# A change to a kernel

A Trainium2 kernel in raw Bass. Each change is traced through the code before it is run; then its result is given, and at the end why.

## The inputs

From the reference program:

~~~python
D_MODEL = 2048
BATCH = 1
SEQ = 256
DEPTH = 1
DEC_BATCH = 8
DEC_SEQ = 1
PAST_LEN = 2048
PAGE_SIZE = 128
CONV_WIDTH = D_MODEL // 2
RET_WIDTH = D_MODEL - CONV_WIDTH
RET_HEADS = 8
RET_HEAD_DIM = RET_WIDTH // RET_HEADS
CONV_K = 3
RET_CHUNK = 128
ROPE_BASE = 10000.0
IN_WIDTH = 3 * CONV_WIDTH + 4 * RET_WIDTH
PEER_HEADS = 8
PEER_NKEYS = 128
PEER_N = PEER_NKEYS * PEER_NKEYS
PEER_QDIM = 256
PEER_HALF = PEER_QDIM // 2
PEER_TOPK = 16
PEER_TOKEN_BLOCK = 128
EPS = 1e-6
GN_EPS = 1e-5
kernel_name = "hymba_conv_retention_peer_step"
_drawn_inputs = setup_inputs
def setup_inputs(seed: int = 0) -> dict:
    key = jax.random.key(seed)
    ks = jax.random.split(key, 16)
    f32 = jnp.float32
    nrm = lambda k, s, sc: jax.random.normal(k, s, f32) * sc
    return {
        'x_prompt': nrm(ks[0], (BATCH, SEQ, D_MODEL), 1.0),
        'x_sample': nrm(ks[1], (DEC_BATCH, DEC_SEQ, D_MODEL), 1.0),
        'state_conv': nrm(ks[2], (DEPTH, DEC_BATCH, CONV_K - 1, CONV_WIDTH), 1.0),
        'state_ret': nrm(ks[3], (DEPTH, DEC_BATCH, RET_HEADS, RET_HEAD_DIM, RET_HEAD_DIM), 1.0),
        'norm_mix_g': 1.0 + nrm(ks[4], (DEPTH, D_MODEL), 0.02),
        'w_in': nrm(ks[5], (DEPTH, D_MODEL, IN_WIDTH), D_MODEL ** -0.5),
        'conv_w': nrm(ks[6], (DEPTH, CONV_K, CONV_WIDTH), CONV_K ** -0.5),
        'ret_gn_g': 1.0 + nrm(ks[7], (DEPTH, RET_WIDTH), 0.02),
        'ret_gn_b': nrm(ks[8], (DEPTH, RET_WIDTH), 0.02),
        'w_out': nrm(ks[9], (DEPTH, D_MODEL, D_MODEL), D_MODEL ** -0.5),
        'norm_ffn_g': 1.0 + nrm(ks[10], (DEPTH, D_MODEL), 0.02),
        'peer_w_q': nrm(ks[11], (DEPTH, D_MODEL, PEER_HEADS * PEER_QDIM), D_MODEL ** -0.5),
        'peer_sub_keys': nrm(ks[12], (DEPTH, PEER_HEADS, 2, PEER_NKEYS, PEER_HALF), PEER_HALF ** -0.5),
        'peer_u': nrm(ks[13], (DEPTH, PEER_N, D_MODEL), D_MODEL ** -0.5),
        'peer_v': nrm(ks[14], (DEPTH, PEER_N, D_MODEL), PEER_HEADS ** -0.5),
        'norm_final_g': 1.0 + nrm(ks[15], (D_MODEL,), 0.02),
    }
def setup_inputs(seed=0):
    import zlib
    import numpy as np
    out = dict(_drawn_inputs(seed))
    spreads = {}
    factors = {'ret_gn_g': 11.877, 'ret_gn_b': 12.096, 'norm_final_g': 20.664, 'norm_ffn_g': 12.939}
    for name, (base, spread) in spreads.items():
        noise = np.random.default_rng([zlib.crc32(name.encode()), seed]).standard_normal(out[name].shape)
        drawn = base * np.exp(spread * noise) if base else spread * noise
        out[name] = __import__('jax').numpy.asarray(drawn.astype(out[name].dtype))
    for name, factor in factors.items():
        out[name] = (out[name] * factor).astype(out[name].dtype)
    return out
~~~

## The kernel

This version passes the check below. Parts that the changes do not touch are left out, as marked.

~~~python
from contextlib import ExitStack, contextmanager
import numpy as np
import concourse.bass as bass
from concourse import mybir
F32 = mybir.dt.float32
F32R = mybir.dt.float32r
U32 = mybir.dt.uint32
BF16 = mybir.dt.bfloat16
ALU = mybir.AluOpType
ACT = mybir.ActivationFunctionType
AX = mybir.AxisListType
P = 128
D = 2048
NPROMPT, NSAMPLE = 256, 8
T = NPROMPT + NSAMPLE
CH = D // P
HEADS = 8
HD = 128
PAST = 2048
NK, TOPK = 128, 16
SETS = 2 * HEADS
PICKS = HEADS * TOPK
EPS, GN_EPS = 1e-6, 1e-5
HALF = 8
HCOLS = HALF * P
RING = 4
BANKS = 4
GROUP = 8
GROUPS = NK // GROUP
QUARTER = 32
GQ = QUARTER // GROUP
QUARTERS = NK // QUARTER
# ... lines 33 to 40 stand in the diff
W_Q = W_OUT + T_OUT
W_U0 = W_Q + T_Q
W_MAIN = W_U0 + GROUP
# ... lines 44 to 52 stand in the diff
ROW_STARTS = [sum(ROW_LENGTHS[:a]) for a in range(TOPK)]
TOK = ((0, 128), (128, 128), (256, 8))
ROWS = ((P, slice(0, 2)), (NSAMPLE, slice(2, 3)))
CHUNK_ORDER = [HEADS * part + h for h in range(HEADS) for part in (5, 4, 3, 6)] + \
              [HEADS * part + j for j in range(HEADS) for part in (2, 1, 0)]
CONSTS = {}
def layout_consts():
    at = 0
# ... lines 61 to 72 left out
        at, n = CONSTS[name]
# ... lines 74 to 77 left out
    half = HD // 2
# ... lines 79 to 101 left out
        self.eng, self.sem, self.base, self.k = eng, sem, 0, 0
    def did(self, ins):
        ins.then_inc(self.sem, 1)
        self.k += 1
    def wait(self):
        self.eng.wait_ge(self.sem, self.base + self.k)
    @contextmanager
    def fori(self, lo, hi, per):
        base, k = self.base, self.k
        with self.eng.Fori(lo, hi) as i:
            self.base, self.k = base + k + (i - lo) * per, 0
            yield i
            assert self.k == per, f"{self.k} chained instructions in the loop's body, not {per}"
        self.base, self.k = base, k + (hi - lo) * per
def build(nc, halves, xT, conv_state, ret_state, norm_mix, conv_w, gn_g, gn_b, norm_ffn, keysT, norm_fin,
          consts, out_yT, out_conv, out_pret, out_sret):
    with ExitStack() as ctx:
        def sb(name, shape, dt=F32, scope=ctx):
            return scope.enter_context(nc.sbuf_tensor(name, shape, dt))
        def sem(name):
            return ctx.enter_context(nc.semaphore(name))
        raw = sb("raw", [P, RING, HALF, P])
        whi = sb("whi", [P, RING, HALF, P], F32R)
        wlo = sb("wlo", [P, RING, HALF, P], F32R)
        xhi = sb("xhi", [P, CH, T], F32R)
        xlo = sb("xlo", [P, CH, T], F32R)
# ... lines 128 to 137 left out
        pair = sb("pair", [P, 2, T])
# ... lines 139 to 166 left out
        us = sb("us", [P, 3, NSAMPLE], F32, mix)
        sconv = sb("sconv", [P, HEADS, 2, NSAMPLE], F32, mix)
# ... lines 169 to 176 stand in the diff
        gated1 = sb("gated1", [P, 2, PARTS, GB, QUARTER], BF16)
        onehot2 = sb("onehot2", [P, 2, GB, P], BF16)
        def carver(region):
            at = [0]
            def carve(*shape):
                n = int(np.prod(shape))
                at[0] += n
                assert at[0] <= QUARTER * T
                names = " ".join("abcd"[:len(shape)])
# ... lines 186 to 192 stand in the diff
        sc2 = carve(2, NK)
        best4 = carve(2, 4, TOPK)
        idx4 = carve(2, 4, TOPK).bitcast(U32)
        sval = carve(2, HEADS, 2, TOPK)
        sidx = carve(2, HEADS, 2, TOPK)
        cand1 = carve(2, NCAND)
        cand2 = carve(2, NCAND)
        pval = carve(2, TOPK)
        ppos = carve(2, TOPK).bitcast(U32)
        idle = carve(1)
        rows_sb = carve(2, TOPK)
        samp = carve(HEADS, 2, NK)
        packed = carve(2, NK)
# ... lines 206 to 212 stand in the diff
        marks = carve(SETS * TOPK * TOPK // 2).bitcast(BF16)
        marked = carve(SETS * TOPK * TOPK // 2).bitcast(BF16)
        twin = carve(SETS * TOPK).bitcast(BF16).rearrange("p (m d) -> p m d", d=2)
        row_of = carve(SETS, TOPK)
        keys1 = carve(SETS * TOPK // 2).bitcast(BF16)
        keys2 = carve(SETS * TOPK // 2).bitcast(BF16)
# ... lines 219 to 228 left out
        pickv, pick1, pick2 = (picks[:, n] for n in range(3))
        pgate = carve(3, HEADS, TOPK)
# ... lines 231 to 233 left out
        bank = [ctx.enter_context(nc.psum_tensor(f"bank{b}", [P, 512], F32)) for b in range(8)]
        ones, ident, iota = (keep[:, CONSTS[n][0]:sum(CONSTS[n])] for n in ("ones", "ident", "iota"))
# ... lines 236 to 238 left out
        raw_full = [sem(f"raw_full{s}") for s in range(RING)]
        hi_done = sem("hi_done")
        lo_done = sem("lo_done")
        half_used = sem("half_used")
        bank_free = [sem(f"bank_free{b}") for b in range(BANKS)]
# ... lines 244 to 270 left out
        q_ready = sem("q_ready")
        sc_done = sem("sc_done")
        sc_ready = sem("sc_ready")
        top_done = sem("top_done")
# ... lines 275 to 277 left out
        gate_shift = sem("gate_shift")
        gate_exp = sem("gate_exp")
        picks_ready = sem("picks_ready")
        picks_turned = sem("picks_turned")
# ... lines 282 to 287 stand in the diff
        conv_stored = sem("conv_stored")
        dve_step = sem("dve_step")
        block = ctx.enter_context(nc.Block())
        def steps_of(h):
            if not isinstance(h, int):
                return True, True, True
# ... lines 294 to 299 stand in the diff
            for c in range(4):
# ... lines 301 to 310 stand in the diff
            sp.wait_ge(stored, 4 * 16)
            sp.wait_ge(conv_stored, 16)
            sp.wait_ge(st_stored, 32 * HEADS)
# ... lines 314 to 349 left out
        def _(act):
# ... lines 351 to 356 left out
            def ahead(r, k):
                hi_half(r, 2 * k + 2)
                hi_half(r, 2 * k + 3)
# ... lines 360 to 440 left out
            def scores_out(j, b):
# ... lines 442 to 445 left out
                nc.scalar.copy(samp_sets[0:NSAMPLE, bass.ds(j, 1)],
                               bank[4 + b][0:NSAMPLE, 2 * NK:3 * NK].unsqueeze(1)).then_inc(sc_ready, 1)
            r0 = W_Q // 2
            act.wait_ge(keys_in, 32)
            def query_tiles(i):
                for k in range(4):
                    ahead(r0 + i * 2, k)
                    tile_done(r0 + i * 2, k)
                    first = isinstance(i, int) and i == 0
                    if not (first and k < 2):
                        act.wait_ge(sc_done, i * 4 + k - 1)
                    nc.scalar.copy(qs[:, k % 2], bank[k][:, 0:T]).then_inc(q_ready, 1)
                    if not (first and k == 0):
                        scores_out(i * 4 + k - 1, (k - 1) % 2)
            query_tiles(0)
# ... lines 461 to 506 stand in the diff
        def _(pe):
            def half(r, off, out, mh, ml, start, stop, waits=()):
                s = off % RING
                pe.wait_ge(lo_done, RING * r + off + 1)
                for c in range(HALF):
                    for sem_, need in (waits[c] if c in waits else ()):
                        pe.wait_ge(sem_, need)
                    nc.tensor.matmul(out, whi[:, s, c], mh[c], start=start and c == 0, stop=False)
                    nc.tensor.matmul(out, whi[:, s, c], ml[c], start=False, stop=False)
                    mm = nc.tensor.matmul(out, wlo[:, s, c], mh[c], start=False, stop=stop and c == HALF - 1)
                mm.then_inc(half_used, 1)
# ... lines 518 to 521 left out
            def tile(r, k, o4, off, hi_, lo_, waits=({}, {}), between=None):
                out_free(o4, off)
                b = bank[off % BANKS][:, 0:T]
                half(r, 2 * k, b, [hi_[:, c, :] for c in range(HALF)], [lo_[:, c, :] for c in range(HALF)],
                     True, False, waits[0])
                if between:
                    between()
                half(r, 2 * k + 1, b, [hi_[:, HALF + c, :] for c in range(HALF)],
                     [lo_[:, HALF + c, :] for c in range(HALF)], False, True, waits[1])
# ... lines 531 to 627 left out
            def query_tiles(i):
                first = isinstance(i, int) and i == 0
                for k in range(4):
                    w = norm_waits(CH // 2) if first and k == 0 else ({}, {})
                    if first:
                        pe.wait_ge(x1_ready, CH - BANKS + k + 1)
                    else:
                        pe.wait_ge(q_ready, i * 4 + k - 3)
# ... lines 636 to 643 left out
                    half(r, 2 * k + 1, b, [xhi[:, HALF + c, :] for c in range(HALF)],
                         [xlo[:, HALF + c, :] for c in range(HALF)], False, True, w[1])
            query_tiles(0)
# ... lines 647 to 667 stand in the diff
                    pe.wait_ge(gb_out, n - 1)
                for t in range(GB):
                    o = bank[4 + e][:, t * QUARTER:(t + 1) * QUARTER]
                    for part in range(PARTS):
# ... lines 672 to 714 stand in the diff
            v = nc.vector
            ch = Chain(dve, dve_step)
            def lo_half(r, off):
                s = off % RING
                dve.wait_ge(hi_done, RING * r + off + 1)
                v.tensor_tensor(wlo[:, s], raw[:, s], whi[:, s].bitcast(F32), ALU.subtract).then_inc(lo_done, 1)
            def ahead(r, k):
                lo_half(r, 2 * k + 2)
                lo_half(r, 2 * k + 3)
            def tile_done(r, k):
                dve.wait_ge(half_used, RING * r + 2 * k + 2)
# ... lines 726 to 856 left out
            with ch.fori(0, HEADS // 4, 4 * 7) as i:
                r, o4 = W_CONV // 2 + i * 6, W_CONV // BANKS + i * 3
                for j in range(4):
# ... lines 860 to 887 left out
                    ch.wait()
                    v.tensor_tensor(yv[:], yv[:], bank[bb][:, 0:T], ALU.mult).then_inc(bank_free[bb], 1)
                    dve.wait_ge(bank_free[bb], o4 + (3 * j + 2) // BANKS + 1)
                    split_y(HEADS + c)
            with dve.Fori(0, CH // 4) as i:
                for k in range(4):
# ... lines 894 to 897 left out
                    v.tensor_tensor(c, bank[k][:, 0:T].unsqueeze(1), c, ALU.add).then_inc(x1_ready, 1)
            mean_square(1.0 / D, EPS, bank[7][:, 0:T], [(sq_used, 2 * CH)])
            reciprocal_root(HEADS + 2)
            normalise(1)
# ... lines 902 to 908 stand in the diff
                ch.did(last)
                hold()
                for t in every:
# ... lines 912 to 917 stand in the diff
                ch.did(last)
                hold()
# ... lines 920 to 933 stand in the diff
                for t in range(2):
# ... lines 935 to 937 left out
                    last = v.tensor_copy(sidx[:, t, heads], i4)
# ... lines 939 to 946 left out
                        keep_sets(i - 1)
# ... lines 948 to 957 stand in the diff
                for a0, na, nb in RECTS:
                    shape = middle + [na, nb]
                    k = len(middle)
                    place = (slice(None),) * k
                    o = out[place + (slice(at, at + na * nb),)]
                    o = o.rearrange("p (a b) -> p a b", a=na) if k == 1 else o.rearrange("p h (a b) -> p h a b", a=na)
                    last = v.tensor_tensor(o, first[place + (slice(a0, a0 + na),)].unsqueeze(k + 1).to_broadcast(shape),
                                           second[place + (slice(0, nb),)].unsqueeze(k).to_broadcast(shape), ALU.add)
                    at += na * nb
                return last
            def compare(n, m, with_, op):
                shape = [n, m * TOPK, TOPK // 2, 2]
                return v.tensor_tensor(marks[0:n, 0:m * TOPK * TOPK].rearrange("p (q a d) -> p q a d", a=TOPK // 2, d=2),
# ... lines 971 to 984 stand in the diff
                    return x.rearrange("p m k -> p (m k)").unsqueeze(2).to_broadcast([n, m * TOPK, 2])
                v.tensor_copy(lists(keys1)[:, :, 0:1], ids1[:, :, 0:1])
                v.tensor_tensor(lists(keys1)[:, :, 1:], ids1[:, :, 1:], ids1[:, :, :TOPK - 1], ALU.subtract)
                v.tensor_copy(lists(keys2), ids2)
                ch.did(v.tensor_copy(twin[0:n, 0:m * TOPK], pairs(places)))
# ... lines 990 to 1040 stand in the diff
                nt = t.stop - t.start
# ... lines 1042 to 1050 stand in the diff
            ch.did(last)
            ch.wait()
            for n, t in ROWS:
                last = v.reciprocal(precip[0:n, t], ptotal[0:n, t])
            ch.did(last)
            ch.wait()
            for n, t in ROWS:
                nt = t.stop - t.start
# ... lines 1059 to 1064 stand in the diff
            v.tensor_copy(i1T[:], twice(bank[4][:, 0:T]))
            v.tensor_copy(i2T[:], twice(bank[5][:, 0:T]))
            ch.did(v.tensor_copy(gate_parts[:, 0], twice(bank[6][:, 0:T])))
            ch.wait()
            ch.did(v.tensor_tensor(gate_rest[:, 0], bank[6][:, 0:T], gate_parts[:, 0, :, 0], ALU.subtract))
            ch.wait()
            ch.did(v.tensor_copy(gate_parts[:, 1], twice(gate_rest[:, 0])))
            ch.wait()
            ch.did(v.tensor_tensor(gate_parts[:, 2], twice(gate_rest[:, 0]), gate_parts[:, 1], ALU.subtract))
            ch.wait()
            def batch_in(q, n, b, e):
                first = isinstance(n, int) and n == 0
                if not (isinstance(n, int) and n < 2):
                    dve.wait_ge(gb_used, n - 1)
# ... lines 1079 to 1087 left out
                ch.wait()
                shape = [P, GB, QUARTER // 2, 2]
                for part in range(PARTS):
                    last = v.tensor_tensor(gated1[:, e, part].rearrange("p t (a d) -> p t a d", d=2),
                                           onehot1[:].rearrange("p t (a d) -> p t a d", d=2),
# ... lines 1093 to 1119 stand in the diff
                v.tensor_tensor(acc[:, j, :], bank[off % BANKS][:, 0:T], acc[:, j, :], ALU.add)\
                    .then_inc(bank_free[off % BANKS], 1)
# ... lines 1122 to 1151 stand in the diff
                for j in (2 * k, 2 * k + 1):
                    add_out(r, k, j, j)
            mean_square(1.0 / D, EPS, bank[7][:, 0:T], [(sq_used, 3 * CH)])
            reciprocal_root(HEADS + 3)
            for b in range(4):
                for c in range(4 * b, 4 * b + 4):
                    last = v.scalar_tensor_tensor(out=acc[:, c, :], in0=acc[:, c, :], scalar=gains[:, 2, c:c + 1],
                                                  in1=rstd, op0=ALU.mult, op1=ALU.mult)
                last.then_inc(y_out, 1)
# ... lines 1161 to 1174 left out
    halves = np.empty((2 * TILES, P, HALF, P), f)
# ... lines 1176 to 1184 left out
        at = W_MAIN + g * TILES_ROUND
# ... lines 1186 to 1219 left out
~~~

## The check

Each version is built for the chip and then run in the instruction-level simulator with its race detector on. The run must end, and the outputs must be finite and agree with the reference within bounds. A version can fail by a data race, a semaphore race, a deadlock, NaN or inf, wrong values, a read of memory that it has not written, or a refusal by the build. The simulator fills memory that was never written with NaN and refuses most reads of bytes that still belong to an earlier tile. The race detector takes semaphore waits and drains, with what follows from them, as order. Queue order serves between TensorE's matmuls and transposes, except in the row-tile case below; on another engine it does not order a compute instruction's write after an earlier compute instruction's read, whatever the distance. It also counts as data races, when nothing orders them, two engines on one PSUM bank and 32-partition quadrant, reads included; two matmuls from different row tiles of one tiling mode into one bank and quadrant; and two Pool instructions in which different Q7 cores both read or both write the same 16 partitions, the cores being counted from each operand's start partition. A wait on an engine's compute instruction covers its earlier compute instructions. Most reads of SBUF or PSUM bytes last written under another tensor's name are refused, padding included.

## Change 1, to the kernel above

~~~diff
--- before.py
+++ after.py
@@ -33,8 +33,13 @@
 GB = 11
 BATCHES = T // GB
 BSLOTS = (1, 4, 6, 9, 12, 14)
+MORE_SLOTS = (1, 3, 5, 7, 9, 11, 13, 14)
+LATE_SLOTS = (9, 10, 11, 12, 13, 14)
+SHORT_SLOTS = (1, 2, 3, 4, 5, 6)
 PARTS = 3
-assert BATCHES == GQ * len(BSLOTS)
+LEAD = 2 * GQ
+assert BATCHES == GQ * len(BSLOTS) == GQ * len(SHORT_SLOTS) == (GQ - 1) * len(MORE_SLOTS)
+assert BATCHES == len(LATE_SLOTS) + (GQ - 1) * len(SHORT_SLOTS)
 T_HEADS, T_CONV, T_OUT, T_Q = 4 * HEADS, 3 * HEADS, CH, SETS
 W_CONV = T_HEADS
 W_OUT = W_CONV + T_CONV
@@ -44,9 +49,16 @@
 TILES_ROUND = 2 * GROUP
 TILES = W_MAIN + (GROUPS - 1) * TILES_ROUND + GROUP
 OUTS_ROUND = GROUP + CH
+C_LEAD = W_U0
+C_MAIN = C_LEAD + LEAD * GROUP
+C_TAIL = C_MAIN + LEAD * TILES_ROUND
+assert C_TAIL + (GROUPS - LEAD) * GROUP == TILES
 FREED_U0 = (T_HEADS + T_CONV) // BANKS
-FREED_MAIN = FREED_U0 + GROUP // BANKS
+FREED_MAIN = FREED_U0 + LEAD * GROUP // BANKS
+FREED_TAIL = FREED_MAIN + LEAD * OUTS_ROUND // BANKS
 CONST_LOADS = 8
+EXP_AT = 15
+TURN_AT = 27
 RECTS = ((0, 1, 16), (1, 3, 8), (4, 4, 3), (8, 8, 1))
 NCAND = sum(na * nb for _, na, nb in RECTS)
 ROW_LENGTHS = [nb for _, na, nb in RECTS for _ in range(na)]
@@ -169,8 +181,10 @@
         conv_out = sb("conv_out", [P, HEADS, 2 + 2 * NSAMPLE], F32, mix)
         yv = sb("yv", [P, T], F32, mix)
         mix.close()
-        gates = sb("gates", [P, 2, QUARTER, T])
-        gel = sb("gel", [P, GROUP, T])
+        hid = sb("hid", [P, 2 * QUARTER, T])
+        scope = ExitStack()
+        route_mem = sb("route_mem", [P, QUARTER * T], F32, scope)
+        scope.close()
         wexp_hi = sb("wexp_hi", [P, GROUP, T], F32R)
         wexp_lo = sb("wexp_lo", [P, GROUP, T], F32R)
         onehot1 = sb("onehot1", [P, GB, QUARTER], BF16)
@@ -186,7 +200,7 @@
                 return region[:, at[0] - n:at[0]].rearrange(f"p ({names}) -> p {names}",
                                                             **dict(zip("abcd", shape)))
             return carve
-        carve = carver(gates[:, 1].rearrange("p a t -> p (a t)"))
+        carve = carver(hid[:, QUARTER:2 * QUARTER].rearrange("p a t -> p (a t)"))
         keys_sb = carve(SETS, NK)
         qs = carve(2, T)
         sc = carve(2, 2, NK)
@@ -206,7 +220,7 @@
         packed2 = carve(2, NK)
         pshift = carve(3, HEADS, TOPK)
         pexp = carve(3, HEADS, TOPK)
-        carve = carver(gates[:, 0].rearrange("p a t -> p (a t)"))
+        carve = carver(route_mem[:])
         cand = carve(2, HEADS, NCAND)
         places = carve(2, HEADS, TOPK)
         rows16 = carve(TOPK).bitcast(BF16).rearrange("p (n a) -> p n a", n=2)
@@ -282,6 +296,7 @@
         gb_ready = sem("gb_ready")
         gb_used = sem("gb_used")
         gb_out = sem("gb_out")
+        wh_ready = sem("wh_ready")
         w_ready = sem("w_ready")
         y_out = sem("y_out")
         stored = sem("stored")
@@ -294,6 +309,17 @@
             return h < HEADS, 1 <= h <= HEADS, h >= 2
         def tokens_of(b):
             return bass.ds(b * GB, GB)
+        def slot_of(g, k):
+            return bass.ds((g % LEAD) * GROUP + k, 1)
+        def expanded(buf):
+            if buf is None:
+                return wexp_hi, wexp_lo
+            return xhi[:, buf * GROUP:(buf + 1) * GROUP], xlo[:, buf * GROUP:(buf + 1) * GROUP]
+        def u_tile(g):
+            return W_U0 if isinstance(g, int) and g == 0 else W_MAIN + (g - 1) * TILES_ROUND
+        def v_tile(g):
+            last = isinstance(g, int) and g == GROUPS - 1
+            return W_MAIN + g * TILES_ROUND + (0 if last else GROUP)
         @block.sync
         def _(sp):
             sp.dma_start(keep[:], consts[:, 0:KEEP]).then_inc(keep_in, 16)
@@ -301,10 +327,28 @@
                 sp.dma_start(acc[:, 4 * c:4 * c + 4, :], xT[:, 4 * c:4 * c + 4, :]).then_inc(x_in[c], 16)
             for s in range(RING):
                 sp.dma_start(raw[:, s], halves[s]).then_inc(raw_full[s], 16)
-            with sp.Fori(1, 2 * TILES // RING) as r:
+            def fetch(n, at):
                 for s in range(RING):
-                    sp.wait_ge(lo_done, r * RING + s - (RING - 1))
-                    sp.dma_start(raw[:, s], halves[r * RING + s]).then_inc(raw_full[s], 16)
+                    sp.wait_ge(lo_done, n + s - (RING - 1))
+                    sp.dma_start(raw[:, s], halves[at + s]).then_inc(raw_full[s], 16)
+            turns = 2 * GROUP // RING
+            with sp.Fori(1, 2 * (C_LEAD + GROUP) // RING) as r:
+                fetch(r * RING, r * RING)
+            with sp.Fori(1, LEAD) as g:
+                for i in range(turns):
+                    fetch(2 * (C_LEAD + g * GROUP) + i * RING, 2 * u_tile(g) + i * RING)
+            with sp.Fori(0, LEAD) as g:
+                n = 2 * (C_MAIN + g * TILES_ROUND)
+                for i in range(turns):
+                    fetch(n + i * RING, 2 * u_tile(g + LEAD) + i * RING)
+                for i in range(turns):
+                    fetch(n + 2 * GROUP + i * RING, 2 * v_tile(g) + i * RING)
+            with sp.Fori(LEAD, GROUPS - 1) as g:
+                for i in range(turns):
+                    fetch(2 * (C_TAIL + (g - LEAD) * GROUP) + i * RING, 2 * v_tile(g) + i * RING)
+            g = GROUPS - 1
+            for i in range(turns):
+                fetch(2 * (C_TAIL + (g - LEAD) * GROUP) + i * RING, 2 * v_tile(g) + i * RING)
             for c in range(4):
                 sp.wait_ge(y_out, c + 1)
                 sp.dma_start(out_yT[:, 4 * c:4 * c + 4, :], acc[:, 4 * c:4 * c + 4, :]).then_inc(stored, 16)
@@ -461,46 +505,63 @@
             with act.Fori(1, SETS // 4) as i:
                 query_tiles(i)
             scores_out(SETS - 1, (SETS - 1) % 2)
-            def gelu_out(r, k, w_need):
+            def gelu_out(r, k, g):
                 tile_done(r, k)
-                if w_need is not None:
-                    act.wait_ge(w_ready, w_need)
                 b = k % BANKS
-                nc.scalar.activation(gel[:, k], bank[b][:, 0:T], ACT.Gelu).then_inc(bank_free[b], 1)
-            for k in range(GROUP):
-                ahead(W_U0 // 2, k)
-                gelu_out(W_U0 // 2, k, None)
-            act.wait_ge(gate_shift, 1)
-            nc.scalar.activation(pexp[:, 0:2], pshift[:, 0:2], ACT.Exp)
-            nc.scalar.activation(pexp[0:NSAMPLE, 2], pshift[0:NSAMPLE, 2], ACT.Exp).then_inc(gate_exp, 1)
-            def batch_out(q, n, b, even):
-                act.wait_ge(gb_used, n + 1)
-                src = bank[4 + even][:, 0:GB * QUARTER].rearrange("p (t a) -> p a t", t=GB)
-                nc.scalar.copy(gates[:, q % 2, :, tokens_of(b)], src).then_inc(gb_out, 1)
-            with act.Fori(0, BATCHES // 2) as i:
-                for e in range(2):
-                    batch_out(0, i * 2 + e, i * 2 + e, e)
-            def rounds(q, g, rr, build):
-                r = W_MAIN // 2 + g * (TILES_ROUND // 2)
+                nc.scalar.activation(hid[:, slot_of(g, k)], bank[b][:, 0:T].unsqueeze(1), ACT.Gelu)\
+                    .then_inc(bank_free[b], 1)
+            for g in range(GQ):
+                for k in range(GROUP):
+                    r = (C_LEAD + g * GROUP) // 2
+                    ahead(r, k)
+                    if g * GROUP + k == EXP_AT:
+                        act.wait_ge(gate_shift, 1)
+                        nc.scalar.activation(pexp[:, 0:2], pshift[:, 0:2], ACT.Exp)
+                        nc.scalar.activation(pexp[0:NSAMPLE, 2], pshift[0:NSAMPLE, 2], ACT.Exp).then_inc(gate_exp, 1)
+                    gelu_out(r, k, g)
+            act.wait_ge(picks_turned, 1)
+            with act.Fori(GQ, LEAD) as g:
+                for k in range(GROUP):
+                    r = C_LEAD // 2 + g * (GROUP // 2)
+                    ahead(r, k)
+                    gelu_out(r, k, g)
+            def weigh_hi(g, k, q, freed, buf):
+                if k == 0:
+                    act.wait_ge(half_used, freed)
+                    act.wait_ge(gb_out, (q + 1) * BATCHES)
+                nc.scalar.copy(expanded(buf)[0][:, k:k + 1], hid[:, slot_of(g, k)]).then_inc(wh_ready, 1)
+            def rounds(g, q, after):
+                r = C_MAIN // 2 + g * (TILES_ROUND // 2)
                 for k in range(TILES_ROUND):
                     ahead(r, k)
+                    if k < GROUP:
+                        weigh_hi(g, k, q, RING * r, None)
+                    elif after:
+                        weigh_hi(g + 1, k - GROUP, q + 1, RING * r + 2 * GROUP, 0)
                     if 0 < k <= GROUP:
-                        gelu_out(r, k - 1, g * GROUP + k)
-                    if build and k - 1 in BSLOTS:
-                        slot = BSLOTS.index(k - 1)
-                        b = rr * len(BSLOTS) + slot
-                        batch_out(q + 1, (q + 1) * BATCHES + b, b, slot % 2)
-            with act.Fori(0, QUARTERS - 1) as q:
-                with act.Fori(0, GQ) as rr:
-                    rounds(q, q * GQ + rr, rr, True)
-            with act.Fori(0, GQ - 1) as rr:
-                rounds(QUARTERS - 1, (QUARTERS - 1) * GQ + rr, rr, False)
-            r = W_MAIN // 2 + (GROUPS - 1) * (TILES_ROUND // 2)
+                        act.wait_ge(w_ready, g * GROUP + k)
+                        gelu_out(r, k - 1, g + LEAD)
+            def v_round(g, q, buf):
+                r = C_TAIL // 2 + (g - LEAD) * (GROUP // 2)
+                for k in range(GROUP):
+                    ahead(r, k)
+                    weigh_hi(g + 1, k, q, RING * r, 1 - buf)
+            with act.Fori(0, GQ) as g:
+                rounds(g, 0, False)
+            with act.Fori(GQ, LEAD - 1) as g:
+                rounds(g, 1, False)
+            rounds(LEAD - 1, 1, True)
+            for g in range(LEAD, LEAD + GQ - 1):
+                v_round(g, 2, g % 2)
+            with act.Fori(0, GQ // 2) as i:
+                for e in range(2):
+                    v_round(LEAD + GQ - 1 + i * 2 + e, 3, 1 - e)
+            r = C_TAIL // 2 + (GROUPS - 1 - LEAD) * (GROUP // 2)
             for c in range(CH):
                 if c % 2 == 0 and c // 2 < GROUP - 1:
                     ahead(r, c // 2)
                 act.wait_ge(bank_free[c % BANKS],
-                            FREED_MAIN + (GROUPS - 1) * (OUTS_ROUND // BANKS) + c // BANKS + 1)
+                            FREED_TAIL + (GROUPS - 1 - LEAD) * (CH // BANKS) + c // BANKS + 1)
                 squares_of(c, 2 * CH + c, acc[:, c, :])
             root(HEADS + 3)
         @block.tensor
@@ -647,21 +708,6 @@
             with pe.Fori(1, SETS // 4) as i:
                 query_tiles(i)
             score(SETS - 1, (SETS - 1) % 2)
-            for k in range(GROUP):
-                if k < BANKS:
-                    pe.wait_ge(q_ready, SETS - BANKS + k + 1)
-                    b = bank[k][:, 0:T]
-                    for s in range(2):
-                        half(W_U0 // 2, 2 * k + s, b, [xhi[:, s * HALF + c, :] for c in range(HALF)],
-                             [xlo[:, s * HALF + c, :] for c in range(HALF)], s == 0, s == 1)
-                else:
-                    tile(W_U0 // 2, k, FREED_U0, k, xhi, xlo)
-            pe.wait_ge(picks_ready, 1)
-            for b, src in ((4, pick1), (5, pick2), (6, pgate)):
-                for t, (t0, n) in enumerate(TOK):
-                    flat = src[:, t].rearrange("p h k -> p (h k)")
-                    mm = nc.tensor.transpose(bank[b][:, t0:t0 + n], flat[0:n], ident[0:n, 0:n])
-            mm.then_inc(picks_turned, 1)
             def batch(n, e):
                 pe.wait_ge(gb_ready, n + 1)
                 if not (isinstance(n, int) and n < 2):
@@ -672,43 +718,83 @@
                         mm = nc.tensor.matmul(o, onehot2[:, e, t], gated1[:, e, part, t],
                                               start=part == 0, stop=part == PARTS - 1)
                 mm.then_inc(gb_used, 1)
-            for n in range(2):
-                batch(n, n)
-            with pe.Fori(1, BATCHES // 2) as i:
-                for e in range(2):
-                    batch(i * 2 + e, e)
-            def v_tiles(r, k0, o4, off0, g, hook):
+            for k in range(GROUP):
+                if k < BANKS:
+                    pe.wait_ge(q_ready, SETS - BANKS + k + 1)
+                    b = bank[k][:, 0:T]
+                    for s in range(2):
+                        half(C_LEAD // 2, 2 * k + s, b, [xhi[:, s * HALF + c, :] for c in range(HALF)],
+                             [xlo[:, s * HALF + c, :] for c in range(HALF)], s == 0, s == 1)
+                else:
+                    tile(C_LEAD // 2, k, FREED_U0, k, xhi, xlo)
+            def lead_tile(g, k):
+                tile(C_LEAD // 2 + g * (GROUP // 2), k, FREED_U0 + g * (GROUP // BANKS), k, xhi, xlo)
+            with pe.Fori(1, TURN_AT // GROUP) as g:
+                for k in range(GROUP):
+                    lead_tile(g, k)
+            for n in range(TURN_AT // GROUP * GROUP, TURN_AT):
+                lead_tile(n // GROUP, n % GROUP)
+            pe.wait_ge(picks_ready, 1)
+            for b, src in ((4, pick1), (5, pick2), (6, pgate)):
+                for t, (t0, n) in enumerate(TOK):
+                    flat = src[:, t].rearrange("p h k -> p (h k)")
+                    mm = nc.tensor.transpose(bank[b][:, t0:t0 + n], flat[0:n], ident[0:n, 0:n])
+            mm.then_inc(picks_turned, 1)
+            for n in range(TURN_AT, QUARTER):
+                lead_tile(n // GROUP, n % GROUP)
+            def lead_group(g, first):
+                for k in range(GROUP):
+                    lead_tile(g, k)
+                    if k in SHORT_SLOTS:
+                        slot = SHORT_SLOTS.index(k)
+                        n = slot if first else (g - GQ) * len(SHORT_SLOTS) + slot
+                        batch(n, slot % 2)
+            lead_group(GQ, True)
+            with pe.Fori(GQ + 1, LEAD) as g:
+                lead_group(g, False)
+            def v_tiles(r, k0, o4, off0, g, buf, hook):
+                w_hi, w_lo = expanded(buf)
                 for k in range(GROUP):
                     for s in range(2):
                         off = off0 + 2 * k + s
                         out_free(o4, off)
                         w = {0: [(w_ready, (g + 1) * GROUP)]} if k == 0 and s == 0 else {}
-                        half(r, 2 * (k0 + k) + s, bank[off % BANKS][:, 0:T], [wexp_hi[:, c] for c in range(GROUP)],
-                             [wexp_lo[:, c] for c in range(GROUP)], True, True, w)
+                        half(r, 2 * (k0 + k) + s, bank[off % BANKS][:, 0:T], [w_hi[:, c] for c in range(GROUP)],
+                             [w_lo[:, c] for c in range(GROUP)], True, True, w)
                     hook(k0 + k)
-            def rounds(q, g, rr, build):
-                r = W_MAIN // 2 + g * (TILES_ROUND // 2)
+            def rounds(g, n0, slots):
+                r = C_MAIN // 2 + g * (TILES_ROUND // 2)
                 o4 = FREED_MAIN + g * (OUTS_ROUND // BANKS)
                 def hook(k):
-                    if build and k in BSLOTS:
-                        slot = BSLOTS.index(k)
-                        batch((q + 1) * BATCHES + rr * len(BSLOTS) + slot, slot % 2)
+                    if k in slots:
+                        slot = slots.index(k)
+                        batch(n0 + slot, slot % 2)
                 for k in range(GROUP):
                     tile(r, k, o4, k, xhi, xlo)
                     hook(k)
-                v_tiles(r, GROUP, o4, GROUP, g, hook)
-            with pe.Fori(0, QUARTERS - 1) as q:
-                with pe.Fori(0, GQ) as rr:
-                    rounds(q, q * GQ + rr, rr, True)
-            with pe.Fori(0, GQ - 1) as rr:
-                rounds(QUARTERS - 1, (QUARTERS - 1) * GQ + rr, rr, False)
-            g = GROUPS - 1
+                v_tiles(r, GROUP, o4, GROUP, g, None, hook)
+            def v_round(g, n0, buf, hook=None):
+                def batches(k):
+                    if n0 is not None and k in SHORT_SLOTS:
+                        slot = SHORT_SLOTS.index(k)
+                        batch(n0 + slot, slot % 2)
+                v_tiles(C_TAIL // 2 + (g - LEAD) * (GROUP // 2), 0, FREED_TAIL + (g - LEAD) * (CH // BANKS), 0, g, buf,
+                        hook or batches)
+            with pe.Fori(0, GQ) as g:
+                rounds(g, BATCHES + g * len(BSLOTS), BSLOTS)
+            with pe.Fori(GQ, LEAD - 1) as g:
+                rounds(g, 2 * BATCHES + (g - GQ) * len(MORE_SLOTS), MORE_SLOTS)
+            rounds(LEAD - 1, 3 * BATCHES, LATE_SLOTS)
+            for g in range(LEAD, LEAD + GQ - 1):
+                v_round(g, 3 * BATCHES + len(LATE_SLOTS) + (g - LEAD) * len(SHORT_SLOTS), g % 2)
+            with pe.Fori(0, GQ // 2) as i:
+                for e in range(2):
+                    v_round(LEAD + GQ - 1 + i * 2 + e, None, 1 - e)
             def squares_before(k):
                 for c in (2 * k - 2, 2 * k - 1):
                     if c >= 0:
                         add_squares(c, 2 * CH + c)
-            v_tiles(W_MAIN // 2 + g * (TILES_ROUND // 2), 0, FREED_MAIN + g * (OUTS_ROUND // BANKS), 0, g,
-                    squares_before)
+            v_round(GROUPS - 1, None, (GROUPS - 1) % 2, squares_before)
             squares_before(GROUP)
         @block.vector
         def _(dve):
@@ -902,7 +988,15 @@
             def hold():
                 ch.wait()
                 v.memset(idle, 0.0)
-            def top16(vals, idx, src, tmp):
+            paced = [2 * C_LEAD + 2]
+            def pace():
+                n = paced[0]
+                if n < 2 * (C_LEAD + QUARTER) + 2:
+                    lo_half(n // RING, n % RING)
+                    paced[0] = n + 1
+            def no_step():
+                pass
+            def top16(vals, idx, src, tmp, step=no_step):
                 every = range(len(src))
                 for t in every:
                     last = v.max(vals[t][:, 0:8], src[t])
@@ -912,6 +1006,7 @@
                     v.max_index(idx[t][:, 0:8], vals[t][:, 0:8], src[t])
                     last = v.match_replace(tmp[t], vals[t][:, 0:8], src[t], -3.0e38)
                 ch.did(last)
+                step()
                 hold()
                 for t in every:
                     last = v.max(vals[t][:, 8:16], tmp[t])
@@ -920,14 +1015,14 @@
                 for t in every:
                     last = v.max_index(idx[t][:, 8:16], vals[t][:, 8:16], tmp[t])
                 return last
-            def top_set(j, b, k):
+            def top_set(j, b, k, step=no_step):
                 dve.wait_ge(sc_ready, j + 1)
                 if not (isinstance(j, int) and j == 0):
                     dve.wait_ge(top_done, j)
                 ch.wait()
                 v.memset(idle, 0.0)
                 top16([best4[:, t, k] for t in range(2)], [idx4[:, t, k] for t in range(2)],
-                      [sc[:, b, t] for t in range(2)], [sc2[:, t] for t in range(2)]).then_inc(top_done, 1)
+                      [sc[:, b, t] for t in range(2)], [sc2[:, t] for t in range(2)], step).then_inc(top_done, 1)
             def keep_sets(i):
                 dve.wait_ge(top_done, i * 4 + 4)
                 heads = bass.ds(i * 2, 2)
@@ -948,10 +1043,11 @@
             query_tiles(0)
             with ch.fori(1, SETS // 4, 4 * 3 + 1) as i:
                 query_tiles(i)
-            ahead(W_U0 // 2, 0)
-            top_set(SETS - 1, 1, 3)
+            pace()
+            top_set(SETS - 1, 1, 3, pace)
             keep_sets(SETS // 4 - 1)
             ch.wait()
+            pace()
             def sums(out, lists, middle):
                 first, second = lists
                 at = 0
@@ -971,14 +1067,15 @@
                                        twin[0:n, 0:m * TOPK].unsqueeze(2).to_broadcast(shape),
                                        with_[0:n].rearrange("p (a d) -> p a d", d=2).unsqueeze(1).to_broadcast(shape),
                                        op)
-            def marked_sum(out, n, m, values):
+            def marked_sum(out, n, m, values, step):
                 def view(x):
                     return x[0:n, 0:m * TOPK * TOPK].rearrange("p (m k a) -> p m k a", k=TOPK, a=TOPK)
                 ch.did(v.tensor_tensor(view(marked), view(marks), values.to_broadcast([n, m, TOPK, TOPK]), ALU.mult))
+                step()
                 ch.wait()
                 ch.did(v.tensor_reduce(out, view(marked), AX.X, ALU.add))
                 ch.wait()
-            def decode(n, m, places, ids1, ids2, out1, out2):
+            def decode(n, m, places, ids1, ids2, out1, out2, step=no_step):
                 def lists(x):
                     return x[0:n, 0:m * TOPK].rearrange("p (m a) -> p m a", a=TOPK)
                 def pairs(x):
@@ -990,51 +1087,56 @@
                 ch.wait()
                 ch.did(compare(n, m, rows16[:, 0], ALU.is_ge))
                 ch.wait()
-                marked_sum(out1, n, m, lists(keys1).unsqueeze(2))
-                marked_sum(row_of[0:n, 0:m], n, m, rows16[0:n, 1].unsqueeze(1).unsqueeze(1))
+                marked_sum(out1, n, m, lists(keys1).unsqueeze(2), step)
+                marked_sum(row_of[0:n, 0:m], n, m, rows16[0:n, 1].unsqueeze(1).unsqueeze(1), step)
+                step()
                 ch.did(v.tensor_tensor(twin[0:n, 0:m * TOPK], pairs(places), pairs(row_of[0:n, 0:m]), ALU.subtract))
                 ch.wait()
                 ch.did(compare(n, m, iota16[:, 0:TOPK], ALU.is_equal))
                 ch.wait()
-                marked_sum(out2, n, m, lists(keys2).unsqueeze(2))
+                marked_sum(out2, n, m, lists(keys2).unsqueeze(2), step)
             dve.wait_ge(keys_in, 32)
             v.tensor_copy(iota16[:], iota)
             ch.did(v.tensor_copy(rows16, rows_sb))
+            for t in range(2):
+                last = sums(cand[:, t], (sval[:, t, :, 0], sval[:, t, :, 1]), [P, HEADS])
+            ch.did(last)
+            def route(h):
+                sel = slice(h, h + 1)
+                ch.wait()
+                ch.did(v.tensor_copy(cand1.unsqueeze(2), cand[:, :, sel]))
+                hold()
+                ch.did(top16([pval[:, t] for t in range(2)], [ppos[:, t] for t in range(2)],
+                             [cand1[:, t] for t in range(2)], [cand2[:, t] for t in range(2)], pace))
+                ch.wait()
+                v.tensor_copy(pickv[:, 0:2, sel], pval.unsqueeze(2))
+                ch.did(v.tensor_copy(places[:, :, sel], ppos.unsqueeze(2)))
+            for h in range(2):
+                pace()
+                route(h)
+            pace()
             n = HEADS * NSAMPLE
             dve.wait_ge(packed_in, 16 * HEADS)
             last = top16([pkval[0:n, c] for c in range(2)], [pkidx[0:n, c] for c in range(2)],
-                         [packed[0:n, c] for c in range(2)], [packed2[0:n, c] for c in range(2)])
+                         [packed[0:n, c] for c in range(2)], [packed2[0:n, c] for c in range(2)], pace)
             ch.did(last)
             ch.wait()
             ch.did(v.tensor_copy(pkids[0:n, :, 0], pkidx[0:n]))
             ch.did(sums(pkcand[0:n], (pkval[0:n, 0], pkval[0:n, 1]), [n]))
+            pace()
             hold()
             ch.did(top16([pkbest[0:n]], [pkpos[0:n]], [pkcand[0:n]], [pkcand2[0:n]]))
+            pace()
             ch.wait()
             ch.did(v.tensor_copy(pkplaces[0:n, 0], pkpos[0:n]))
             ch.wait()
             decode(n, 1, pkplaces[0:n], pkids[0:n, 0], pkids[0:n, 1], pkpicks[0:n, 1:2], pkpicks[0:n, 2:3])
             v.memset(idle, 0.0).then_inc(packed_done, 1)
-            for t in range(2):
-                last = sums(cand[:, t], (sval[:, t, :, 0], sval[:, t, :, 1]), [P, HEADS])
-            ch.did(last)
-            def route(i, e):
-                h = bass.ds(i * 2 + e, 1)
-                ch.wait()
-                ch.did(v.tensor_copy(cand1.unsqueeze(2), cand[:, :, h]))
-                hold()
-                ch.did(top16([pval[:, t] for t in range(2)], [ppos[:, t] for t in range(2)],
-                             [cand1[:, t] for t in range(2)], [cand2[:, t] for t in range(2)]))
-                ch.wait()
-                v.tensor_copy(pickv[:, 0:2, h], pval.unsqueeze(2))
-                ch.did(v.tensor_copy(places[:, :, h], ppos.unsqueeze(2)))
-            ahead(W_U0 // 2, 1)
-            route(0, 0)
-            route(0, 1)
-            with ch.fori(1, HEADS // 2, 2 * 6) as i:
-                for e in range(2):
-                    ahead(W_U0 // 2 + i, e)
-                    route(i, e)
+            pace()
+            for h in range(2, HEADS):
+                pace()
+                route(h)
+            pace()
             ch.wait()
             dve.wait_ge(unpacked_in, 16 * HEADS)
             for n, t in ROWS:
@@ -1042,9 +1144,16 @@
                 last = v.tensor_tensor(pshift[0:n, t], pickv[0:n, t],
                                        pickv[0:n, t, :, 0:1].to_broadcast([n, nt, HEADS, TOPK]), ALU.subtract)
             last.then_inc(gate_shift, 1)
-            def all_heads(x):
-                return x.rearrange("p t h k -> p (t h) k")
-            decode(P, SETS, all_heads(places), all_heads(sidx[:, :, :, 0]), all_heads(sidx[:, :, :, 1]), all_heads(pick1[:, 0:2]), all_heads(pick2[:, 0:2]))
+            assert paced[0] <= 2 * (C_LEAD + EXP_AT) + 4
+            pace()
+            def some_heads(x, i):
+                return x.rearrange("p t h k -> p (t h) k")[:, 4 * i:4 * i + 4]
+            for i in range(SETS // 4):
+                decode(P, 4, some_heads(places, i), some_heads(sidx[:, :, :, 0], i), some_heads(sidx[:, :, :, 1], i),
+                       some_heads(pick1[:, 0:2], i), some_heads(pick2[:, 0:2], i), pace)
+                pace()
+            while paced[0] < 2 * (C_LEAD + EXP_AT) + 2:
+                pace()
             dve.wait_ge(gate_exp, 1)
             for n, t in ROWS:
                 last = v.tensor_reduce(ptotal[0:n, t], pexp[0:n, t], AX.X, ALU.add)
@@ -1059,6 +1168,8 @@
                 last = v.tensor_tensor(pgate[0:n, t], pexp[0:n, t],
                                        precip[0:n, t].unsqueeze(3).to_broadcast([n, nt, HEADS, TOPK]), ALU.mult)
             last.then_inc(picks_ready, 1)
+            while paced[0] < 2 * (C_LEAD + TURN_AT) + 2:
+                pace()
             dve.wait_ge(picks_turned, 1)
             def twice(x):
                 return x.unsqueeze(2).to_broadcast([P, T, 2])
@@ -1093,27 +1204,31 @@
                                            gate_parts[:, part, tokens_of(b)].unsqueeze(2).to_broadcast(shape),
                                            ALU.mult)
                 last.then_inc(gb_ready, 1)
-            for n in range(2):
-                batch_in(0, n, n, n)
-            with ch.fori(1, BATCHES // 2, 2) as i:
-                for e in range(2):
-                    batch_in(0, i * 2 + e, i * 2 + e, e)
-            for b in range(BANKS):
-                dve.wait_ge(bank_free[b], FREED_MAIN)
-            def weigh(q, g, rr, r, k):
-                o4 = FREED_MAIN + (g - 1) * (OUTS_ROUND // BANKS)
-                if k == 0:
-                    dve.wait_ge(half_used, RING * r)
-                    dve.wait_ge(gb_out, (q + 1) * BATCHES)
-                dve.wait_ge(bank_free[k % BANKS], o4 + k // BANKS + 1)
-                if k > 1:
-                    dve.wait_ge(w_ready, g * GROUP + k - 1)
-                gate = gates[:, bass.ds(q % 2, 1), bass.ds(rr * GROUP + k, 1), :].rearrange("p a b t -> p (a b t)")
-                ch.did(v.tensor_tensor(pair[:, k % 2], gel[:, k], gate, ALU.mult))
-                ch.wait()
-                ch.did(v.tensor_copy(wexp_hi[:, k], pair[:, k % 2]))
-                ch.wait()
-                v.tensor_tensor(wexp_lo[:, k], pair[:, k % 2], wexp_hi[:, k].bitcast(F32), ALU.subtract)\
+            def batch_gate(q, n, b, e):
+                dve.wait_ge(gb_used, n + 1)
+                here = hid[:, bass.ds((q % 2) * QUARTER, QUARTER), tokens_of(b)]
+                v.tensor_tensor(here, bank[4 + e][:, 0:GB * QUARTER].rearrange("p (t a) -> p a t", t=GB), here,
+                                ALU.mult).then_inc(gb_out, 1)
+            def batches_at(k, slots, q, b0):
+                for step, do in ((k + 1, batch_in), (k - 1, batch_gate)):
+                    if step in slots:
+                        slot = slots.index(step)
+                        do(q, q * BATCHES + b0 + slot, b0 + slot, slot % 2)
+            def hidden(freed):
+                for b in range(BANKS):
+                    dve.wait_ge(bank_free[b], freed)
+            while paced[0] < 2 * (C_LEAD + QUARTER) + 2:
+                pace()
+            for g in range(GQ):
+                for k in range(GROUP):
+                    ahead(C_LEAD // 2 + (GQ + g) * (GROUP // 2), k)
+                    if g == 0 and k == SHORT_SLOTS[0] + 1:
+                        hidden(FREED_U0 + QUARTER // BANKS)
+                    batches_at(k, SHORT_SLOTS, 0, g * len(SHORT_SLOTS))
+            def weigh_lo(g, k, buf):
+                dve.wait_ge(wh_ready, g * GROUP + k + 1)
+                hi, lo = expanded(buf)
+                v.tensor_tensor(lo[:, k:k + 1], hid[:, slot_of(g, k)], hi[:, k:k + 1].bitcast(F32), ALU.subtract)\
                     .then_inc(w_ready, 1)
             def add_out(r, k, off, j):
                 dve.wait_ge(half_used, RING * r + 2 * k + j % 2 + 1)
@@ -1122,30 +1237,47 @@
             def add_tile(r, k):
                 for j in (2 * (k - GROUP), 2 * (k - GROUP) + 1):
                     add_out(r, k, GROUP + j, j)
-            def rounds(q, g, rr, build):
-                r = W_MAIN // 2 + g * (TILES_ROUND // 2)
+            def add_pair(r, k):
+                for j in (2 * k, 2 * k + 1):
+                    add_out(r, k, j, j)
+            def rounds(g, q, b0, slots, after):
+                r = C_MAIN // 2 + g * (TILES_ROUND // 2)
                 for k in range(TILES_ROUND):
                     ahead(r, k)
                     if k < GROUP:
-                        weigh(q, g, rr, r, k)
-                    elif k > GROUP:
-                        add_tile(r, k - 1)
-                    if build and k + 1 in BSLOTS:
-                        slot = BSLOTS.index(k + 1)
-                        b = rr * len(BSLOTS) + slot
-                        batch_in(q + 1, (q + 1) * BATCHES + b, b, slot % 2)
+                        weigh_lo(g, k, None)
+                    else:
+                        if after:
+                            weigh_lo(g + 1, k - GROUP, 0)
+                        if k > GROUP:
+                            add_tile(r, k - 1)
+                    if after and k == LATE_SLOTS[0] + 1:
+                        hidden(FREED_MAIN + (LEAD - 1) * (OUTS_ROUND // BANKS) + GROUP // BANKS)
+                    batches_at(k, slots, q, b0)
                 add_tile(r, TILES_ROUND - 1)
-            per_round = 2 * GROUP + len(BSLOTS)
-            with ch.fori(0, QUARTERS - 1, GQ * per_round) as q:
-                with ch.fori(0, GQ, per_round) as rr:
-                    rounds(q, q * GQ + rr, rr, True)
-            q = QUARTERS - 1
-            with ch.fori(0, GQ - 1, 2 * GROUP) as rr:
-                rounds(q, q * GQ + rr, rr, False)
-            g = GROUPS - 1
-            r = W_MAIN // 2 + g * (TILES_ROUND // 2)
-            for k in range(GROUP):
-                weigh(q, g, GQ - 1, r, k)
+            def v_round(g, b0, buf):
+                r = C_TAIL // 2 + (g - LEAD) * (GROUP // 2)
+                for k in range(GROUP):
+                    ahead(r, k)
+                    weigh_lo(g + 1, k, 1 - buf)
+                    if k:
+                        add_pair(r, k - 1)
+                    if b0 is not None:
+                        batches_at(k, SHORT_SLOTS, QUARTERS - 1, b0)
+                add_pair(r, GROUP - 1)
+            hidden(FREED_MAIN)
+            with ch.fori(0, GQ, len(BSLOTS)) as g:
+                rounds(g, 1, g * len(BSLOTS), BSLOTS, False)
+            hidden(FREED_MAIN + GQ * OUTS_ROUND // BANKS)
+            with ch.fori(GQ, LEAD - 1, len(MORE_SLOTS)) as g:
+                rounds(g, 2, (g - GQ) * len(MORE_SLOTS), MORE_SLOTS, False)
+            rounds(LEAD - 1, 3, 0, LATE_SLOTS, True)
+            for g in range(LEAD, LEAD + GQ - 1):
+                v_round(g, len(LATE_SLOTS) + (g - LEAD) * len(SHORT_SLOTS), g % 2)
+            with ch.fori(0, GQ // 2, 0) as i:
+                for e in range(2):
+                    v_round(LEAD + GQ - 1 + i * 2 + e, None, 1 - e)
+            r = C_TAIL // 2 + (GROUPS - 1 - LEAD) * (GROUP // 2)
             for k in range(GROUP):
                 if k < GROUP - 1:
                     ahead(r, k)
~~~

### Trace

1. Hunks in order.
 - Constants: MORE/LATE/SHORT_SLOTS, LEAD=8, C_LEAD, C_MAIN, C_TAIL, FREED_*, EXP_AT=15, TURN_AT=27.
 - SBUF: `hid` [P,64,T] replaces `gates` and `gel`; `route_mem` sits in a scope closed before `wexp_hi`. The carvers move to `hid[:, 32:64]` and `route_mem`.
 - Semaphore `wh_ready`; helpers `slot_of`, `expanded`, `u_tile`, `v_tile`.
 - sp: `fetch` reads the halves in a new order.
 - ACT: gelu into `hid`, exp at tile 15, `weigh_hi` into `wexp_hi` or `xhi`.
 - PE: 64 lead tiles, transposes after 27, batches in new slots, v-only rounds.
 - DVE: `pace`, decode in four parts, routing reordered, `batch_gate` in place, `weigh_lo`, new rounds.

2. Constants. W_U0 = 32+24+16+16 = 88 and W_MAIN = 96. TILES = 96+15*16+8 = 344. C_MAIN = 152, C_TAIL = 280, and 280+64 = 344, so the assert holds. BATCHES = 24 = 4*6 = 3*8 = 6+3*6. FREED_U0 = 14, FREED_MAIN = 30, FREED_TAIL = 30+48 = 78.

3. sp order. The first loop brings halves 4..191. For g=1, n=192 and at = 2*96. For g=7, n=288 and at = 2*(96+96). Round g=0 starts at n=304 with u_tile(8)=208, then v_tile(0)=104. The last fetch uses v_tile(15)=96+240=336, whose 8 tiles end at 344. `wait_ge(lo_done, n + s - (RING - 1))` requires half n+s-4 to be consumed, which frees the slot; `lo_half` itself waits `hi_done`. Closed.

4. Space and aliases. Before: 67584+8448+27456 bytes from that offset (27456 is wexp, onehot and gated). After: 67584 plus the larger of 33792 and 27456, which is less. Does a routing read come after a `wexp`/`onehot` write over `route_mem`? `batch_in` first writes after `dve.wait_ge(picks_turned, 1)`. The transposes signalling it are the last PE readers, and DVE's own reads precede `batch_in`. ACT's `wexp_hi` comes later, after 24 gb_out. The placement of `picks`, `gate_parts` and `i1T` is in omitted lines. The first carver's names are all printed and none of these is among them.

5. Does gelu damage routing data in `hid[:, 32:64]`? Groups 0..3 write slots 0..31. Group 4 starts at slot 32 after `act.wait_ge(picks_turned, 1)`. By then `pexp` and `sval` have been read, and the packed and unpacked DMAs were awaited by DVE. `idle` also lies there, but its last printed memset belongs to routing. Closed.

6. `hid[:, 0:32]` is now written earlier over bytes of the closed `mix` scope. Compute readers precede via the query chain. DMA stores from `conv_out` depend on waits in omitted lines. ACT has waited `keys_in` 32, but whether that DMA follows the stores is not printed. This is a residual risk.

7. Pacing. DVE starts at half 178. Calls before `gate_shift`: 1, 1, 1 for the last set; 4 for two routes; 1; 1 in the packed top16; 1, 1, 1; 12 for six routes; 1. That is 25, so paced = 203, under the assert's 210. ACT stops at tile 15 after `ahead`, with high halves to 176+33 = 209 converted, so DVE never starves. Then 1+20 calls reach 224. `picks_ready` is raised, and the loop continues to 232. PE needs halves to 229 for tile 26 before its transposes. Half 231 needs slot 3 free of half 227, which is tile 25. No cycle. The next loop ends at 242, then `ahead` for group 4 begins with its halves 2 and 3 (242, 243). Exact.

8. Quarter 0. Group 4, k=0: `batch_in` slot 0. k=1: slot 1. k=2: `hidden(14+8)`, slot 2 (gb_used ≥ 1), then gate 0. PE batch 0 follows tile 1; batch 2 follows tile 3 and waits gb_out 1. The gate reads one PSUM operand and one SBUF operand, 352 columns in bank 4+e, legal for VectorE by the Trainium skill's PSUM page. It runs in place on disjoint token columns. Group 7, k=7 gives the 24th gate.

9. Could PE write bank 4+e while DVE reads it? Batch n waits gb_out ≥ n-1, that is, the gate of batch n-2 in the same bank. Slot counts 6, 8, 6, 6 are even, so parity holds. The transposes in banks 4..6 are read by DVE before its first `gb_ready`. Closed.

10. Main rounds. Slot 0 at g=0: `weigh_hi` waits half_used 304 and gb_out 24, then `wh_ready`; `weigh_lo` waits it and raises `w_ready`. Gelu of group 8 into slot 0 waits w_ready ≥ 1. That value descends from ACT's read as well, so the same-engine write after read is ordered by semaphore. Rounds 0..3 gate slots 32..63 after bank_free 30, while gelu fills 0..31. Rounds 4..6 gate 0..31 after bank_free 54. ACT needs gb_out 48 from round 4, and round 3 at k=15 supplies it.

11. Round 7. u tiles read `xhi`; `weigh_hi(8, 0, 2, RING*r+16, 0)` overwrites `xhi[:, 0:8]` only after 16 halves of the round. gb_out 72 came at round 6, k=15. ACT then runs gelu of tile 7 after that wait. Does the wait need this gelu? half_used for tile 7 needs bank 3 freed by tile 3 only. DVE at k=10 waits bank_free 30+42+2 = 74, met by that gelu. LATE slot s: in at k=8+s, PE after 9+s, gate at 10+s. PE off 12 needs the add of off 8, done by DVE at k=9. No cycle.

12. Tail. g=8 uses buf 0; g=11..14 use 1-e = 1, 0, 1, 0, equal to g%2; g=15 uses 1. Each `weigh_hi` into 1-buf waits half_used at the round's start, so round g-1 has finished with that buffer. gb_out 96 is needed from g=11; gates 6+18 finish at g=10, k=7. The final ACT count 78+28+c//4+1 matches the adds.

13. Chain counts. `batch_in` contributes one, as the old 2*GROUP+len(BSLOTS) shows. The loops give 6, 8 and 0, so the assertions hold. Decode in four pieces reuses `keys1`, `marks` and `twin` only after `marked_sum`'s closing `ch.wait()`. `cand` is now summed after the `ch.wait()` behind `keep_sets`.

14. No fault follows from the printed lines. The riskiest new access is the overwrite of `xhi` with weighted values, closed by `act.wait_ge(half_used, freed)`. The one open point is the earlier gelu over old `mix` bytes, where a failure would be a data race. A pass is the likelier forecast.

Verdict before the run: it passes the check (chance of passing: 77 in 100).

### Result

The version passed the check. It also gave the right result on a Trainium2 chip.

## Why change 1 passed

A near version deadlocked:

~~~text
DeadlockException: Deadlock detected!
simulate(): machine quiescent with 47 timeline(s) still parked — deadlock:
  core 0 I-15832: parked on SemWait { wait: SyncWait { sync_type: semaphore, id: 151, ant_name: Some("picks_turned"), wait_mode: sem_ge_imm, wait_value: Some(1), wait_reg: None }, receive_overhead_ns: 7 }
  core 0 I-1807: parked on SemWait { wait: SyncWait { sync_type: semaphore, id: 106, ant_name: Some("half_used"), wait_mode: sem_ge_imm, wait_value: Some(226), wait_reg: None }, receive_overhead_ns: 8 }
[cut]
~~~

From that version to this one (the hunks that bear on the fault; 9 others are left out):

~~~diff
--- before.py
+++ after.py
@@ -1165,4 +1169,6 @@
                                        precip[0:n, t].unsqueeze(3).to_broadcast([n, nt, HEADS, TOPK]), ALU.mult)
             last.then_inc(picks_ready, 1)
+            while paced[0] < 2 * (C_LEAD + TURN_AT) + 2:
+                pace()
             dve.wait_ge(picks_turned, 1)
             def twice(x):
~~~

It holds because DVE feeds PE enough weight halves before it blocks on PE's transposes. PE runs lead tiles 0 to 26 (`TURN_AT = 27`) before it reaches the transposes that raise `picks_turned`. Tile 26 uses halves 228 and 229, and `half` waits `lo_done` up to 230.

DVE's printed paces start at half 178. They make 25 halves before `gate_shift`, reaching 203, then 1 + 4 × 5, reaching 224. The passing version then has `while paced[0] < 2 * (C_LEAD + TURN_AT) + 2: pace()`, which runs to 232 before `dve.wait_ge(picks_turned, 1)`.

The near version lacks that loop. With the printed paces, DVE enters the wait with halves up to 223 made. PE cannot run lead tile 24, which needs halves 224 and 225, and so never reaches the transposes. The message fits: one wait is `picks_turned` at 1, the other `half_used` at 226, which is 2 × (88 + 24) + 2, the completion of tile 24. The first is likely DVE and the second likely ACT's `tile_done`; the message names no engine.

The deciding rule comes from the code: each half is made by DVE in its own program order, so a wait placed before them stops them. The new slot tables play no part: the deadlock comes before any of them is used.

The trace in hindsight. The forecast was right. Step 7 decided it: it recounted the paces to 224, saw the loop go on to 232, and set this against PE's need of half 229.

Step 7 is false in "ACT stops at tile 15 after `ahead`, with high halves to 176+33 = 209 converted". Before `gate_shift`, `lo_done` is at most 203, and `fetch` waits `lo_done` at n − 3, so no half beyond 206 has been fetched and tile 15's `ahead` cannot be finished. The conclusion stands.

Steps 4, 6 and 13 leaned on left-out lines: the place of `picks` and `gate_parts`, the stores out of `mix`, and the body of `batch_in`. The pass settles step 6's doubt for the checker in this version.

To carry over. When one engine both produces paced work for a second engine and waits for a signal that the second raises only after a fixed number of that work's items, count the items produced before the wait against the last item needed before the signal.
